# A change to a kernel

A Trainium2 kernel in raw Bass. Each change is traced through the code before it is run; then its result is given, and at the end why.

## The inputs

From the reference program:

~~~python
D_MODEL = 2048
BATCH = 1
SEQ = 256
DEPTH = 1
GRID_W = 64
CTX_LEN = 256
D_MIX = D_MODEL
GDN_HEADS = 8
GDN_DK = 128
GDN_DV = 128
GDN_W = GDN_HEADS * GDN_DV
FOURIER_W = D_MIX - GDN_W
FOURIER_GROUPS = 8
FOURIER_GC = FOURIER_W // FOURIER_GROUPS
CONV_K = 5
CHUNK = 64
D_FF = 5632
N_MOD = 9
RMS_EPS = 1e-6
L2_EPS = 1e-6
DT_MIN = 1e-3
DT_MAX = 1e-1
P_IN = 4 * GDN_W + 4 * GDN_HEADS + FOURIER_W
kernel_name = 'hybrid_gdn_fnet_macaron_prefix'
_drawn_inputs = setup_inputs
def setup_inputs(seed: int = 0) -> dict:
    key = jax.random.key(seed)
    ks = jax.random.split(key, 24)
    f32 = jnp.float32
    nrm = lambda kk, shape, fan: jax.random.normal(kk, shape, f32) * (fan ** -0.5)
    gain = lambda kk, shape: 1.0 + 0.02 * jax.random.normal(kk, shape, f32)
    dt = jnp.exp(jax.random.uniform(ks[14], (DEPTH, 2, GDN_HEADS), f32, math.log(DT_MIN), math.log(DT_MAX)))
    return {
        'x': jax.random.normal(ks[0], (BATCH, SEQ, D_MODEL), f32),
        'c': jax.random.normal(ks[1], (BATCH, D_MODEL), f32),
        'ctx': jax.random.normal(ks[2], (BATCH, CTX_LEN, D_MODEL), f32),
        'c_ctx': jax.random.normal(ks[3], (D_MODEL,), f32),
        'w_mod': 0.5 * nrm(ks[4], (DEPTH, D_MODEL, N_MOD * D_MODEL), D_MODEL),
        'b_mod': 0.02 * jax.random.normal(ks[5], (DEPTH, N_MOD * D_MODEL), f32),
        'g_pre': gain(ks[6], (DEPTH, 3, D_MODEL)),
        'g_post': gain(ks[7], (DEPTH, 3, D_MODEL)),
        'w1_gate': nrm(ks[8], (DEPTH, D_MODEL, D_FF), D_MODEL),
        'w1_up': nrm(ks[9], (DEPTH, D_MODEL, D_FF), D_MODEL),
        'w1_down': nrm(ks[10], (DEPTH, D_FF, D_MODEL), D_FF),
        'w_in': nrm(ks[11], (DEPTH, D_MODEL, P_IN), D_MODEL),
        'conv_w': nrm(ks[12], (DEPTH, CONV_K, 3 * GDN_W), CONV_K),
        'a_log': jnp.log(jax.random.uniform(ks[13], (DEPTH, 2, GDN_HEADS), f32, 1.0, 16.0)),
        'dt_bias': dt + jnp.log(-jnp.expm1(-dt)),
        'g_onorm': gain(ks[15], (DEPTH, GDN_DV)),
        'w_out': nrm(ks[16], (DEPTH, D_MIX, D_MODEL), D_MIX),
        'w2_gate': nrm(ks[17], (DEPTH, D_MODEL, D_FF), D_MODEL),
        'w2_up': nrm(ks[18], (DEPTH, D_MODEL, D_FF), D_MODEL),
        'w2_down': nrm(ks[19], (DEPTH, D_FF, D_MODEL), D_FF),
    }
def setup_inputs(seed=0):
    import zlib
    import numpy as np
    out = dict(_drawn_inputs(seed))
    spreads = {}
    factors = {'c_ctx': 3.379, 'g_pre': 5.954, 'g_post': 7.649, 'g_onorm': 8.0}
    for name, (base, spread) in spreads.items():
        noise = np.random.default_rng([zlib.crc32(name.encode()), seed]).standard_normal(out[name].shape)
        drawn = base * np.exp(spread * noise) if base else spread * noise
        out[name] = __import__('jax').numpy.asarray(drawn.astype(out[name].dtype))
    for name, factor in factors.items():
        out[name] = (out[name] * factor).astype(out[name].dtype)
    return out
~~~

## The kernel

This version passes the check below. Parts that the changes do not touch are left out, as marked.

~~~python
from contextlib import ExitStack
import numpy as np
import concourse.bass as bass
from concourse import mybir
F32 = mybir.dt.float32
F32R = mybir.dt.float32r
ALU = mybir.AluOpType
ACT = mybir.ActivationFunctionType
ds = bass.ds
P = 128
D = 2048
KT = D // P
CTX = 256
SEQ = 256
TOK = CTX + SEQ
DFF = 5632
HEADS = 8
GROUP = 512
ROUNDS = DFF // GROUP
GT = GROUP // P
N_MOD = 9
CHUNK = 64
STEPS = TOK // CHUNK
LSTEPS = SEQ // CHUNK
# ... lines 25 to 27 left out
RAW_SLOTS = 4
UNIT = 1024
PART_SLOTS = 4
# ... lines 31 to 36 left out
PAT_B = "w" * 12
PAT_IN = "w" * 4
# ... lines 39 to 42 left out
        self.pos = before.pos + before.iters * len(before.pattern) if before else 0
        self.weight = before.weight + before.iters * before.pattern.count("w") if before else 0
        self.iters, self.pattern = iters, pattern
        self.at = [n for n, c in enumerate(pattern) if c == "w"]
# ... lines 47 to 55 left out
S_F = Segment(S_Z, 2, PAT_IN)
S_OUT = Segment(S_F, 4, PAT_IN)
S_F2 = Segment(S_OUT, ROUNDS - 1, PAT_B)
S_F2L = Segment(S_F2, 1, PAT_B)
N_FULL = 4
N_PAIR = 10
N_EARLY = 5
C2_COLS = (N_PAIR - N_EARLY) * CHUNK + 2 * P + 4 * SEQ
# ... lines 64 to 75 left out
def shape_constants():
# ... lines 77 to 94 left out
    c2 = np.concatenate([x.astype(np.float64) for x in masks] + [np.cos(pc), np.sin(pc), cos_t, sin_t], 1)
    return c1, c2.astype(np.float32)
def build_layer(nc, x, c, ctx, c_ctx, w_mod, b_mod, g_pre, g_post, w1_gate, w1_up, w1_down, w_in, conv_w,
                a_log, dt_bias, g_onorm, w_out, w2_gate, w2_up, w2_down, const1, const2, out):
    with ExitStack() as es:
        R_XN = 16512
        R_ACC = R_XN + 65536
        R_H = R_ACC + 32768
        R_RAW = R_H + 16384
        R_PARTS = R_RAW + 32768
        R_TMP = R_PARTS + 32768
# ... lines 106 to 108 left out
        def sb(name, shape, offset, dt=F32):
            size = int(np.prod(shape[1:])) * 4
            assert offset % 32 == 0 and offset + size <= R_END, name
            return nc.alloc_sbuf_tensor_at(name, shape, dt, offset=offset)
        class Bump:
            def __init__(self, at, end):
                self.at, self.end = at, end
            def __call__(self, name, shape, dt=F32):
                t = sb(name, shape, self.at, dt)
                self.at += (int(np.prod(shape[1:])) * 4 + 31) // 32 * 32
                assert self.at <= self.end, name
                return t
        raw = sb("raw", [P, RAW_SLOTS, 2 * UNIT], R_RAW)
        parts = sb("parts", [P, PART_SLOTS, 2, UNIT], R_PARTS, F32R)
        xn = sb("xn", [P, 2, KT, TOK], R_XN, F32R)
        xn2 = sb("xn2", [P, 2, KT, SEQ], R_XN, F32R)
# ... lines 125 to 166 left out
        conv_rows = sb("conv_rows", [24, TAPS, P], R_H)
        R_LATE = cb.at
        masks4 = cb("masks4", [P, N_FULL, P])
        sc_all = cb("sc_all", [P, N_SC, HEADS, STEPS])
        cpad = sb("cpad", [P, KT, 32], R_LATE)
        mod_row = sb("mod_row", [P, 512], R_LATE)
        cs = sb("cs", [P, KT, 2], R_LATE + 2048)
# ... lines 174 to 195 stand in the diff
        qg = rx("qg", [P, 2, 2, LSTEPS, CHUNK])
        wT = rx("wT", [P, STEPS, P])
        vt = rx("vt", [P, STEPS, P])
        u_buf = rx("u_buf", [P, 2, P])
# ... lines 200 to 207 left out
        early = sb("early", [P, N_EARLY, CHUNK], R_LATE + 4 * P)
# ... lines 209 to 219 left out
        dft_t = c2[:, C_DFT + 2 * P:].rearrange("p (f t n) -> p f t n", f=2, t=2)
# ... lines 221 to 224 left out
        GR_AT, YS_AT = (32, 48, 64), (0, 8, 12)
# ... lines 226 to 228 left out
            return a[:, n, :] if r == 0 else a[:, 2 * n:2 * n + 2, :]
        def slot_of(n, r):
            return wk[:, n % 4, :] if r == 0 else wk[:, n % 4, :].rearrange("p (e c) -> p e c", e=2)
        def half_of(r, n, h):
# ... lines 233 to 238 stand in the diff
            return 16 * G if N == TOK else 16 * ROUNDS + 4 * (G - ROUNDS)
        def tiles_done(G, N):
            return 12 * G if N == TOK else 12 * ROUNDS + 2 * (G - ROUNDS)
        WIDE_BANKS = (2, 6)
# ... lines 243 to 248 left out
        def every(m):
            return m.unsqueeze(1).to_broadcast([P, STEPS, m.shape[1]])
# ... lines 251 to 263 left out
        ps = es.enter_context(nc.psum_tensor("ps", [P, 8, 512], F32))
# ... lines 265 to 268 left out
        raw_landed = [sem(f"raw_landed{n}") for n in range(RAW_SLOTS)]
        raw_free = [sem(f"raw_free{n}") for n in range(RAW_SLOTS)]
        hi_ready = sem("hi_ready")
        even_ready = sem("even_ready")
        units_done = sem("units_done")
# ... lines 274 to 281 left out
        coef_ok, y_scaled, ln_ok, acc3_zero = sem("coef_ok"), sem("y_scaled"), sem("ln_ok"), sem("acc3_zero")
# ... lines 283 to 286 left out
        def chunk_src(w, rows, r0, n_rows, col, n_cols):
            return w[0].rearrange("(k p) n -> p k n", p=P)[:, ds(r0, n_rows), ds(col, n_cols)]
        mod_half, scaled_ctx = sem("mod_half"), sem("scaled_ctx")
        xt_ok, pick_ok, mac_ctx, mod_mm = sem("xt_ok"), sem("pick_ok"), sem("mac_ctx"), sem("mod_mm")
        PER = {
# ... lines 292 to 301 left out
        hs = {k: sem(k) for k in PER}
# ... lines 303 to 310 left out
        class Head:
            def __init__(self, eng, h):
                self.eng, self.h = eng, h
            def wait(self, name, n=None):
                self.eng.wait_ge(hs[name], self.h * PER[name] + (PER[name] if n is None else n))
            def last(self, *names):
                self.ago(1, *names)
            def ago(self, back_by, *names):
                if self.h >= back_by:
                    for name in names:
                        self.eng.wait_ge(hs[name], (self.h - back_by + 1) * PER[name])
# ... lines 322 to 325 left out
        def _(sp):
            def load(seg, i, n, src):
                p = seg.pos + n
                slot, lap = p % RAW_SLOTS, p // RAW_SLOTS
                per = len(seg.pattern) // RAW_SLOTS
                sp.wait_ge(raw_free[slot], per * i + lap + 1)
                k = src.shape[1] if len(src.shape) == 3 else 1
                dst = raw[:, slot, :].rearrange("p (k n) -> p k n", k=k)
                sp.dma_start(dst, src).then_inc(raw_landed[slot], 16)
# ... lines 335 to 356 left out
            for t in range(4):
                src = (ctx if t < 2 else x)[0, (t % 2) * P:(t % 2 + 1) * P, :]
                sp.dma_start(x_in[:, t, :], src).then_inc(x_landed[t], 16)
# ... lines 360 to 373 left out
            with sp.Fori(0, S_A2.iters) as i:
                load_round(S_A2, i, i + 7, i + 5, w1_gate, w1_up, w1_down)
            with sp.Fori(0, S_KV.iters) as i:
                load_pairs(S_KV, i, w_in, 1024)
            load(S_AB, 0, 0, chunk_src(w_in, D, 0, KT, 4096, P))
            with sp.Fori(0, 2) as i:
                load_pairs(S_Q, i, w_in, 0)
            with sp.Fori(0, 2) as i:
                load_pairs(S_Z, i, w_in, 3072)
            with sp.Fori(0, 2) as i:
                load_pairs(S_F, i, w_in, 4096 + 4 * HEADS)
            for slot in range(RAW_SLOTS):
# ... lines 386 to 397 stand in the diff
            for n in range(4):
                t, c0 = n // 2, 1024 * (n % 2)
                sp.wait_ge(out_ok, n + 1)
                sp.dma_start(out[0, t * P:(t + 1) * P, c0:c0 + 1024], acc3[:, t, c0:c0 + 1024]).then_inc(out_sem, 16)
            sp.wait_ge(out_sem, 64)
        @block.gpsimd
        def _(pool):
            for n in range(RAW_SLOTS):
                pool.sem_inc(raw_free[n], 1)
            pool.sem_inc(units_done, PART_SLOTS)
# ... lines 408 to 415 left out
            def gain_in(n, dst):
                pool.wait_ge(row_out, 16 * max(2, n + 1))
                pool.dma_start(dst, gain_rows[n:n + 1, :].to_broadcast([P, D])).then_inc(gr_ok, 16)
            gain_out(0, 0, 4)
            gain_out(1, 1, 4)
            pool.wait_ge(units_done, PART_SLOTS + 2 * S_KV.weight - 8)
# ... lines 422 to 436 left out
            pool.wait_ge(units_done, PART_SLOTS + 2 * S_OUT.weight)
# ... lines 438 to 442 left out
            pool.wait_ge(hs["qk_mm"], HEADS)
            gain_in(2, gr_mid[:])
            pool.wait_ge(y_scaled, YS_AT[2])
# ... lines 446 to 448 left out
        def gates_act(act, part):
# ... lines 450 to 461 left out
                act.wait_ge(A["ab_m"], 1)
                nc.scalar.activation(ab_ln, ab_ln, ACT.Exp).then_inc(A["ab_me"], 1)
            if part == 3:
# ... lines 465 to 471 stand in the diff
                nc.scalar.activation(flat(d_mat[:]), ps[:, B_A, :], ACT.Exp).then_inc(hs["e_exp"], 1)
            def transposed(a):
                a.wait("nT_mm")
                a.ago(2, "y_mm", "s_half")
                nc.scalar.activation(flat(n_T[:, a.h % 2]), ps[:, B_B, :], ACT.Copy).then_inc(hs["nT_ok"], 1)
            def values(m, g):
                m.wait("vT", g + 1)
                m.last("vt_mm")
                for c_ in range(4):
                    nc.scalar.activation(vb[:, 4 * g + c_, :], ps[:, B_A, P * c_:P * c_ + P], ACT.Copy,
# ... lines 482 to 488 left out
            def query_decays(m):
                m.wait("dT_mm")
                m.last("p_half")
                nc.scalar.activation(flat(dT[:]), ps[:, B_A, 0:SEQ], ACT.Exp).then_inc(hs["dT_exp"], 1)
            def fnet_mid(m):
                m.wait("f_a")
                m.last("f_b")
                nc.scalar.activation(flat(f_mid[:]), ps[:, B_A, :], ACT.Copy).then_inc(hs["f_mid_ok"], 1)
# ... lines 497 to 500 left out
            def w_out_of(m):
                m.wait("w_mm")
                m.last("oT_mm")
                for half, rows in enumerate(HALVES):
                    nc.scalar.activation(wT[:, :, rows],
                                         ps[:, B_XT + half, :].rearrange("p (s c) -> p s c", c=CHUNK),
                                         ACT.Copy).then_inc(hs["w_ok"], 1)
            def vt_out_of(m, g):
                m.wait("vt_mm", g + 1)
                m.last("u_ok")
                nc.scalar.activation(flat(grp(vt, g)), ps[:, (B_Y, B_XT)[g], :], ACT.Copy).then_inc(hs["vt_ok"], 1)
# ... lines 512 to 522 left out
            def out_hi(b):
                b.wait("o_n2")
                nc.scalar.activation(flat(xn2[:, 0, b.h:b.h + 1, :]), o_out[:], ACT.Copy).then_inc(hs["o_hi"], 1)
            act.wait_ge(norm_ok, 2 * HEADS)
            for i in range(-1, HEADS + 1):
# ... lines 528 to 536 left out
                if a:
                    transposed(a)
                if m:
                    values(m, 0)
# ... lines 541 to 548 stand in the diff
                    fnet_hi(m)
                    w_out_of(m)
                    vt_out_of(m, 0)
                    vt_out_of(m, 1)
            last = Head(act, HEADS - 1)
# ... lines 554 to 556 left out
        def _(act):
            def split_hi(seg, i, j, b):
                n = len(seg.pattern) if j == len(seg.at) else seg.at[j]
                p = seg.pos + n
                w = seg.weight + j
                slot, lap = p % RAW_SLOTS, p // RAW_SLOTS
                unit = 2 * w + b
                if b == 0:
                    act.wait_ge(raw_landed[slot], 16 * (lap + 1) + 16 * (len(seg.pattern) // RAW_SLOTS) * i)
                act.wait_ge(units_done, unit + 1 + 2 * len(seg.at) * i)
                nc.scalar.activation(parts[:, unit % PART_SLOTS, 0, :], raw[:, slot, b * UNIT:(b + 1) * UNIT],
                                     ACT.Copy).then_inc(hi_ready, 1)
# ... lines 569 to 577 left out
            def ffn_round(seg, i, G, N, gpart, row=None, last=False, j0=0, sums=None, early=False):
                ubase = PART_SLOTS + 2 * (seg.weight + j0) + 2 * len(seg.at) * i
                for u in range(24):
                    if u in (8, 16):
                        s = u // 8 - 1
                        act.wait_ge(h_ok, 2 * G + s + 2)
                        nc.scalar.activation(gpart[:, 0, 2 * s:2 * s + 2, :], h_f32[:, :, 0:N],
                                             ACT.Copy).then_inc(h_hi, 1)
# ... lines 586 to 590 left out
                    if u in (4, 12):
# ... lines 592 to 596 left out
                        else:
                            act.wait_ge(units_done, ubase + u)
# ... lines 599 to 602 left out
                    if row is not None and u == 20:
                        act.wait_ge(mod_mm, row - 1)
                        act.wait_ge(mod_ok, row + 7)
                        nc.scalar.activation(mod_row[:], ps[:, 7, :], ACT.Copy).then_inc(mod_copied, 1)
# ... lines 607 to 609 left out
            def first_copy(q, r):
                p = S_ST.pos + S_ST.mods[8 * q + 4 * r + 3]
                act.wait_ge(raw_free[p % RAW_SLOTS], p // RAW_SLOTS + 2)
                if q:
                    act.wait_ge(mod_T, 2 * (q - 1) + r + 1)
                nc.scalar.activation(mod_row_st[:, r, :], ps[:, 6 + r, :], ACT.Copy).then_inc(mod_copied, 1)
            def first_round():
                for s in range(2):
                    if s == 0:
                        act.wait_ge(units_done, PART_SLOTS + 2 * S_R0.weight)
                        nc.scalar.activation(silu_g[:], ps[:, 0:2, :], ACT.Silu).then_inc(silu_ok, 1)
                for u in range(16):
                    if u in (4, 8):
                        s = u // 4 - 1
                        act.wait_ge(h_ok, s + 2)
                        nc.scalar.activation(h_parts[:, 0, 2 * s:2 * s + 2, :], h_f32[:], ACT.Copy).then_inc(h_hi, 1)
# ... lines 626 to 634 left out
            act.dma_start(vec_rows[:, V_BMOD:V_BMOD + N_MOD, :],
                          b_mod[0].rearrange("(v k p) -> k v p", p=P, k=KT)).then_inc(vec_in, 16)
# ... lines 637 to 678 left out
            def inv_root(n, num, total, logs, roots):
# ... lines 680 to 682 left out
                nc.scalar.activation(logs[:, 0:num], total[:, 0:num], ACT.Ln, scale=1.0 / D, bias=eps_b).then_inc(ln_ok, 1)
                act.wait_ge(ln_ok, n - 1)
                nc.scalar.activation(roots[:, 0:num], logs[:, 0:num], ACT.Exp, scale=-0.5).then_inc(rb_ok, 1)
            def norms(r, num, dst, next_units):
# ... lines 687 to 698 left out
                def hi(n):
                    act.wait_ge(v_dv if n % 2 else v_ok, (VD_AT if n % 2 else V_AT)[r] + 2 * (n // 2) + 2)
                    nc.scalar.activation(item(dst[:, 0], r, n), slot_of(n, r), ACT.Copy).then_inc(v_hi, 1)
# ... lines 702 to 725 left out
            def evict(n, N):
# ... lines 727 to 733 left out
                if n >= CONV_PAIRS:
                    t = 2 * (n - KV_PAIRS)
                    nc.scalar.activation(qzf[:, t:t + 2, :], ps[:, bank:bank + 2, 0:N],
                                         ACT.Silu if n < Z_PAIRS else ACT.Copy).then_inc(proj_copied, 1)
# ... lines 738 to 755 left out
            for n, (seg, i, pr) in enumerate(PROJ):
                N = TOK if n < KV_PAIRS else SEQ
                if n == KV_PAIRS:
                    act.wait_ge(xn_ok, 2 * KT)
# ... lines 760 to 772 left out
                            norm_root(v // 2 - 1)
                act.wait_ge(units_done, PART_SLOTS + 2 * seg.weight + 8 * i + 4 * pr + 4)
                evict(n, N)
                if n == KV_PAIRS - 1:
# ... lines 777 to 797 stand in the diff
            ffn_round(S_F2, 0, ROUNDS, SEQ, h2_parts, early=True)
            with act.Fori(1, S_F2.iters) as i:
                ffn_round(S_F2, i, i + ROUNDS, SEQ, h2_parts)
            ffn_round(S_F2L, 0, 2 * ROUNDS - 1, SEQ, h2_parts, last=True, sums=(2, acc3))
            inv_root(6, 2, sum_y, ln_y, r_y)
        def gates_dve(dve, part):
            A = ab_sem
            if part == 0:
                dve.wait_ge(units_done, PART_SLOTS + 2 * S_Q.weight)
# ... lines 807 to 830 left out
            if part == 5:
                dve.wait_ge(A["abT"], 1)
                for n in range(2):
                    tr = ps[:, 7, 256 * n:256 * n + 256].rearrange("p (s a h) -> p a h s", a=4, h=HEADS)
# ... lines 835 to 837 left out
                            .then_inc(A["abT_ok"], 1)
            if part == 6:
                dve.wait_ge(A["gexp"], 1)
                nc.vector.tensor_tensor(sc_all[:, K_BG].rearrange("p h s -> p (h s)"),
# ... lines 842 to 848 stand in the diff
                hd = Head(dve, h)
                hd.ago(2, "dT_mm")
                nc.vector.tensor_tensor(gm[:, h % 2], every(P_STRICT),
                                        sc_all[:, K_G, h, :].unsqueeze(2).to_broadcast([P, STEPS, CHUNK]), ALU.mult)\
                    .then_inc(hs["gm_ok"], 1)
            def chunk_half(a):
                a.wait("e_exp")
                a.wait("kk_mm")
                a.last("nT_mm")
# ... lines 858 to 866 left out
            def start_S(a):
# ... lines 868 to 870 left out
                nc.vector.tensor_tensor(S, n_T[:, a.h % 2], every(M1T), ALU.mult).then_inc(hs["s_half"], 1)
# ... lines 872 to 883 left out
            def level_Y(m, lv):
                m.wait("y_mm", lv + 1)
                nc.vector.tensor_tensor(g_Y[:], ps[:, B_Y, :].rearrange("p (s c) -> p s c", c=CHUNK), every(LEVEL[lv]),
                                        ALU.mult).then_inc(hs["y_ok"], 1)
            def level_T(m, lv):
                m.wait("s_ok", lv + 1)
                nc.vector.transpose(flat(g_T[:, m.h % 2]), flat(g_S[:, m.h % 2])).then_inc(hs["t_ok"], 1)
            def level_S(m, lv):
                m.wait("x_mm", lv + 1)
                if lv:
                    m.wait("s_ok", lv)
# ... lines 895 to 897 left out
                nc.vector.tensor_tensor(S, S, ps[:, B_X, :], ALU.subtract).then_inc(hs["s_ok"], 1)
            def query_gates(m):
# ... lines 900 to 902 left out
                nc.vector.tensor_tensor(qg[:, m.h % 2], gam_row[:],
                                        q4.unsqueeze(1).to_broadcast([P, 2, LSTEPS, CHUNK]), ALU.mult)\
                    .then_inc(hs["qg_ok"], 1)
# ... lines 906 to 909 left out
            def query_matrix(m):
# ... lines 911 to 913 left out
                for rows, t, src in ((low, slice(0, 4), p_h[low]), (high, slice(0, 3), p_h[high, 2::-1, :]),
                                     (high, slice(3, 4), p_h[high, 3:4, :])):
                    nc.vector.tensor_tensor(pT[rows, m.h % 2, t, rows], src,
                                            P_INCL[rows].unsqueeze(1).to_broadcast([CHUNK, src.shape[1], CHUNK]),
                                            ALU.mult).then_inc(hs["p_ok"], 1)
            def fnet_out(m):
                m.wait("f_b")
                m.last("f_hi")
                nc.vector.tensor_copy(f_out[:], ps[:, B_B, 0:SEQ]).then_inc(hs["f_v"], 1)
            def fnet_lo(m):
                m.wait("f_hi")
                row = flat(xn2[:, 0, m.h + HEADS:m.h + HEADS + 1, :]).bitcast(F32)
                nc.vector.tensor_tensor(flat(xn2[:, 1, m.h + HEADS:m.h + HEADS + 1, :]), f_out[:], row, ALU.subtract)\
                    .then_inc(hs["f_lo"], 1)
# ... lines 928 to 949 left out
            def output_lo(b):
                b.wait("o_hi")
                nc.vector.tensor_tensor(flat(xn2[:, 1, b.h:b.h + 1, :]), o_out[:],
                                        flat(xn2[:, 0, b.h:b.h + 1, :]).bitcast(F32), ALU.subtract)\
                    .then_inc(hs["o_lo"], 1)
            dve.wait_ge(units_done, PART_SLOTS + 2 * S_OUT.weight)
            dve.wait_ge(norm_ok, 2 * HEADS)
# ... lines 957 to 961 left out
            for i in range(-1, HEADS + 1):
                a, m, b = heads_of(dve, i)
                was = Head(dve, i - 2) if i >= 2 else None
                if b:
                    b.wait("vt_ok")
                if i == HEADS:
                    scan_state(b, 0)
                    output(was)
# ... lines 970 to 979 stand in the diff
                if a:
                    chunk_half(a)
                if b:
# ... lines 983 to 1043 left out
                if b:
                    scan_u(b, 7)
                if i + 2 < HEADS:
                    gates(i + 2)
# ... lines 1048 to 1053 stand in the diff
            own_n = [0]
            def link(ins):
                ins.then_inc(own, 1)
                own_n[0] += 1
                dve.wait_ge(own, own_n[0])
            def split_lo(seg, i, j, b):
                n = len(seg.pattern) if j == len(seg.at) else seg.at[j]
                p = seg.pos + n
                w = seg.weight + j
                slot = p % RAW_SLOTS
                unit = 2 * w + b
                pslot = unit % PART_SLOTS
                dve.wait_ge(hi_ready, unit + 1 + 2 * len(seg.at) * i)
# ... lines 1067 to 1075 stand in the diff
                dve.wait_ge(raw_landed[slot], 16 * (p // RAW_SLOTS + 1) + 16 * per * i)
                if k:
                    p_was = seg.pos + seg.mods[n - 1]
                    dve.wait_ge(raw_free[p_was % RAW_SLOTS], p_was // RAW_SLOTS + 2 + per * i)
                for s in range(0 if both else 1, 2):
                    if k == 0:
                        ins = nc.vector.tensor_scalar(macc[:, s, :], raw[:, slot, :], cs[:, k, s:s + 1], None, ALU.mult)
                    else:
                        ins = nc.vector.scalar_tensor_tensor(macc[:, s, :], raw[:, slot, :], cs[:, k, s:s + 1],
                                                             macc[:, s, :], ALU.mult, ALU.add)
                    ins.then_inc(raw_free[slot] if s else mac_ctx, 1)
            def first_round():
                ubase = PART_SLOTS + 2 * S_R0.weight
                for u in range(16):
                    if u in (4, 8):
                        s = u // 4 - 1
                        dve.wait_ge(units_done, ubase + u)
# ... lines 1093 to 1100 left out
                    if u >= 8 and u % 2:
                        j = (u - 9) // 2
                        for t in range(4):
                            if t < 3:
                                dve.wait_ge(down_tile, 3 * j + t + 1)
                            else:
                                dve.wait_ge(units_done, ubase + u + 1)
                            nc.vector.tensor_copy(acc[:, t, 512 * j:512 * j + 512], ps[:, down_bank(4, j, t), :])\
                                .then_inc(down_added, 1)
            def scale_rows(r, N, a, j, pairs=None):
                tiles = N // P
                cols = slice(512 * j, 512 * j + 512)
                for s in range(tiles // 2) if pairs is None else pairs:
                    dve.wait_ge(gr_ok, GR_AT[r])
                    dve.wait_ge(sq_ok, SQ_Y[r] + tiles * j + 2 * s + 2)
                    nc.vector.tensor_tensor(a[:, 2 * s:2 * s + 2, cols], a[:, 2 * s:2 * s + 2, cols],
                                            gr[:, s, cols].unsqueeze(1).to_broadcast([P, 2, 512]), ALU.mult)\
                        .then_inc(y_scaled, 1)
            def ffn_round(seg, i, G, N, gpart, a, row=None, last=False, j0=0, per=0, k0=0, rows=None, early=False):
                ubase = PART_SLOTS + 2 * (seg.weight + j0) + 2 * len(seg.at) * i
                for u in range(24):
                    if u in (4, 12) and N == SEQ:
                        s = u // 12
                        dve.wait_ge(units_done, ubase + u)
                        dve.wait_ge(h_ok, 2 * G + s + 1)
                        nc.vector.tensor_reduce(silu_g[:, :, 0:N], halves(4 * s), axis=mybir.AxisListType.X, op=ALU.add).then_inc(g_sum, 1)
                    if u in (8, 16):
                        s = u // 8 - 1
                        dve.wait_ge(units_done, ubase + u)
# ... lines 1130 to 1152 left out
                    if u >= 16 and u % 2:
                        j, tiles = (u - 17) // 2, N // P
                        cols = slice(512 * j, 512 * j + 512)
                        if tiles == 2:
                            if j % 2:
                                for e in range(2):
                                    if e == 0:
                                        dve.wait_ge(down_tile, tiles_done(G, N) + j // 2 + 1)
                                    else:
                                        dve.wait_ge(units_done, ubase + u + 1)
# ... lines 1163 to 1167 left out
                        for t in range(tiles):
                            if t < tiles - 1:
                                dve.wait_ge(down_tile, tiles_done(G, N) + (tiles - 1) * j + t + 1)
                            else:
                                dve.wait_ge(units_done, ubase + u + 1)
# ... lines 1173 to 1267 left out
            def residual(r, num, a, resid, dst_rows, done):
                for n in range(2 * num):
                    t, cols = n // 2, slice(1024 * (n % 2), 1024 * (n % 2) + 1024)
                    nc.vector.scalar_tensor_tensor(dst_rows[t][:, cols], a[:, t, cols], r_y[:, t:t + 1],
                                                   resid[:, t, cols], ALU.mult, ALU.add).then_inc(done, 1)
            def norms(r, num, a, resid, dst, next_units):
# ... lines 1274 to 1279 left out
                dve.wait_ge(y_scaled, YS_AT[r + 1])
# ... lines 1281 to 1308 left out
            def conv(n, q):
# ... lines 1310 to 1313 left out
                pos = 0
                for e in range(2):
# ... lines 1316 to 1319 left out
                    for span in range(0 if n < KV_PAIRS else 1, 2):
# ... lines 1321 to 1328 left out
                        if q:
                            dve.wait_ge(conv_op, before + (q - 1) * per + pos + 1)
# ... lines 1331 to 1340 left out
            for n, (seg, i, pr) in enumerate(PROJ):
                for uu in range(4):
                    u = 4 * pr + uu
                    if (n < len(PROJ) - 1 or uu < 2) and not (n == 0 and uu < 2):
                        split_lo(seg, i, u // 2 + 1, u % 2)
# ... lines 1346 to 1350 left out
                    if v >= 3 and v % 2:
                        norm_scale(v // 2 - 1)
                if n == KV_PAIRS - 1:
                    for b in range(2):
# ... lines 1355 to 1364 stand in the diff
                nc.vector.tensor_tensor(y2[:, :, cols], ps[:, 2 * (q % 2):2 * (q % 2) + 2, :],
                                        gr_mid[:, cols].unsqueeze(1).to_broadcast([P, 2, 512]), ALU.mult)\
                    .then_inc(y_scaled, 1)
            norms(1, 2, y2, x1, xn2, lambda b: split_lo(S_F2, 0, 1, b))
            dve.wait_ge(acc3_zero, 1)
            ffn_round(S_F2, 0, ROUNDS, SEQ, h2_parts, acc3, early=True)
            with dve.Fori(1, S_F2.iters) as i:
                ffn_round(S_F2, i, i + ROUNDS, SEQ, h2_parts, acc3)
# ... lines 1373 to 1377 left out
            dve.wait_ge(y_scaled, YS_AT[2] + 4)
            dve.wait_ge(rb_ok, 6)
            residual(2, 2, acc3, y2, [acc3[:, 0, :], acc3[:, 1, :]], out_ok)
        def gates_pe(pe, part):
# ... lines 1382 to 1395 left out
            if part == 1:
                pe.wait_ge(A["abT_ok"], 4)
                pe.wait_ge(masks_in, 16)
                g_all = sc_all[:, K_G].rearrange("p h s -> p (h s)")
# ... lines 1400 to 1406 stand in the diff
                ins.then_inc(hs[name], 1)
            def pair_mm(bank, col, lhsT, rhs, width=CHUNK):
                for rows in HALVES:
                    last = mm(ps[rows, bank, col:col + width], lhsT[rows], rhs[rows])
                return last
            def decay_sums(a):
# ... lines 1413 to 1415 left out
                inc(mm(ps[:, B_A, :], INCL, flat(gm[:, a.h % 2])), "e_mm")
# ... lines 1417 to 1486 left out
            def y_level(m, lv):
                if lv:
                    m.wait("t_ok", lv)
                    m.wait("y_ok", lv)
# ... lines 1491 to 1497 left out
            def x_level(m, lv):
                m.wait("y_ok", lv + 1)
                if lv:
                    m.wait("s_ok", lv)
# ... lines 1502 to 1506 left out
            def solve_w(m):
                m.wait("s_ok")
# ... lines 1509 to 1516 left out
            def solve_v(m, g):
                m.wait("vb_ok")
                if g:
                    m.wait("w_ok")
# ... lines 1521 to 1526 left out
            def scan_read(b, s):
# ... lines 1528 to 1530 left out
                if s >= 4:
                    t = s - 4
                    if t == 0:
                        b.wait("qg_ok")
# ... lines 1535 to 1538 left out
            def scan_write(b, s):
# ... lines 1540 to 1542 left out
                else:
                    b.wait("vt_ok")
                    b.wait("w_ok")
# ... lines 1546 to 1551 left out
                if s >= 4:
                    t = s - 4
                    b.wait("p_ok")
# ... lines 1555 to 1564 left out
            pe.wait_ge(norm_ok, 2 * HEADS)
            pe.wait_ge(nln_ok, 2 * HEADS)
            pe.wait_ge(tile_ok, CONV_PAIRS)
            pe.wait_ge(proj_copied, len(PROJ) - CONV_PAIRS)
            for i in range(-1, HEADS + 1):
# ... lines 1570 to 1572 left out
                    products_k(a)
                if b:
                    scan_write(b, 0)
                if not m:
# ... lines 1577 to 1585 stand in the diff
                if b:
                    scan_read(b, 1)
                token_k(m, 0, a)
                x_level(m, 0)
# ... lines 1590 to 1639 left out
        def _(pe):
            def mm(o, lhsT, rhs, start, stop):
                return nc.tensor.matmul(o, lhsT, rhs, start=start, stop=stop)
            def unit_ready(seg, i, j, b):
                p = seg.pos + seg.at[j]
                w = seg.weight + j
                if b == 0:
                    pe.wait_ge(even_ready, w + 1 + len(seg.at) * i)
                else:
                    pe.wait_ge(raw_free[p % RAW_SLOTS], p // RAW_SLOTS + 2 + (len(seg.pattern) // RAW_SLOTS) * i)
                return (2 * w + b) % PART_SLOTS
            def three(o, slot, c0, act_hi, act_lo, start, stop):
                w_hi, w_lo = parts[:, slot, 0, c0:c0 + P], parts[:, slot, 1, c0:c0 + P]
# ... lines 1653 to 1655 left out
            def side_by_side(bank, slot, c0, act, k, start, stop):
                w_hi, w_lo = parts[:, slot, 0, c0:c0 + P], parts[:, slot, 1, c0:c0 + P]
                mm(ps[:, bank, :].rearrange("p (e n) -> p e n", e=2), w_hi, act[:, :, k, :], start, False)
                return mm(ps[:, bank, 0:SEQ], w_lo, act[:, 0, k, :], False, stop)
            def wide_unit(seg, i, j, b, banks, N, a, twin=False):
# ... lines 1661 to 1669 left out
                last.then_inc(units_done, 1)
            def first_products(q, r, e):
                p = S_ST.pos + S_ST.mods[8 * q + 4 * r + e]
                slot = p % RAW_SLOTS
                pe.wait_ge(raw_landed[slot], 16 * (p // RAW_SLOTS + 1))
# ... lines 1675 to 1710 left out
            def down_unit(seg, i, j, jj, b, G, N, hp, first=False):
# ... lines 1712 to 1719 left out
                for t in range(tiles):
# ... lines 1721 to 1723 left out
                    for kk in range(2):
                        k = 2 * b + kk
                        h_hi_, h_lo_ = hp[:, 0, k, P * t:P * t + P], hp[:, 1, k, P * t:P * t + P]
                        w_hi, w_lo = (parts[:, slot, e, 512 * kk:512 * kk + 512] for e in range(2))
# ... lines 1728 to 1733 left out
            def wide_down(seg, i, j, jp, k, G, hp):
# ... lines 1735 to 1738 left out
                for e in range(2):
                    if jp and k == 0:
                        pe.wait_ge(down_added, added(G, SEQ) + e + 2)
                    for t in range(2):
                        o = ps[:, WIDE_BANKS[e] + t, :]
                        h_hi_, h_lo_ = hp[:, 0, k, P * t:P * t + P], hp[:, 1, k, P * t:P * t + P]
                        w_hi, w_lo = (parts[:, slot, x_, 512 * e:512 * e + 512] for x_ in range(2))
# ... lines 1746 to 1853 left out
            for n, (seg, i, pr) in enumerate(PROJ):
# ... lines 1855 to 1875 left out
                if n == KV_PAIRS - 1:
                    for b in range(2):
                        slot = unit_ready(S_AB, 0, 0, b)
                        for kk in range(8):
# ... lines 1880 to 1903 stand in the diff
                ffn_round(S_F2, i, i + ROUNDS, SEQ, xn2, h2_parts)
            ffn_round(S_F2L, 0, 2 * ROUNDS - 1, SEQ, xn2, h2_parts)
    return nc
_INS = ["x", "c", "ctx", "c_ctx", "w_mod", "b_mod", "g_pre", "g_post", "w1_gate", "w1_up", "w1_down", "w_in",
        "conv_w", "a_log", "dt_bias", "g_onorm", "w_out", "w2_gate", "w2_up", "w2_down"]
# ... lines 1909 to 1924 left out
~~~

## The check

Each version is built for the chip and then run in the instruction-level simulator with its race detector on. The run must end, and the outputs must be finite and agree with the reference within bounds. A version can fail by a data race, a semaphore race, a deadlock, NaN or inf, wrong values, a read of memory that it has not written, or a refusal by the build. The simulator fills memory that was never written with NaN and refuses most reads of bytes that still belong to an earlier tile. The race detector takes semaphore waits and drains, with what follows from them, as order. Queue order serves between TensorE's matmuls and transposes, except in the row-tile case below; on another engine it does not order a compute instruction's write after an earlier compute instruction's read, whatever the distance. It also counts as data races, when nothing orders them, two engines on one PSUM bank and 32-partition quadrant, reads included; two matmuls from different row tiles of one tiling mode into one bank and quadrant; and two Pool instructions in which different Q7 cores both read or both write the same 16 partitions, the cores being counted from each operand's start partition. A wait on an engine's compute instruction covers its earlier compute instructions. Most reads of SBUF or PSUM bytes last written under another tensor's name are refused, padding included.

## Change 1, to the kernel above

~~~diff
--- before.py
+++ after.py
@@ -174,22 +174,26 @@
         pick = sb("pick", [P, 2, 32], R_LATE + 3072)
         fold = sb("fold", [P, 2], R_LATE + 3072 + 256)
         ident, ones = c1[:, 0:P], c1[:, P:2 * P]
-        ra = Bump(R_RAW, R_PARTS)
-        c2 = ra("c2", [P, C2_COLS])
+        slot_bytes = 8 * UNIT
+        ra = Bump(R_RAW, R_RAW + slot_bytes)
         g_T = ra("g_T", [P, 2, STEPS, CHUNK])
         g_S = ra("g_S", [P, 2, STEPS, CHUNK])
-        g_Y = ra("g_Y", [P, STEPS, CHUNK])
-        rp = Bump(R_PARTS, R_TMP)
+        c2 = sb("c2", [P, C2_COLS], R_RAW + 3 * slot_bytes)
+        rp = Bump(R_PARTS, R_PARTS + slot_bytes)
+        n_T = rp("n_T", [P, 2, STEPS, CHUNK])
+        g_Y = rp("g_Y", [P, STEPS, CHUNK])
+        rp = Bump(R_PARTS + slot_bytes, R_PARTS + 2 * slot_bytes)
         kbg = rp("kbg", [P, STEPS, P])
         vb = rp("vb", [P, STEPS, P])
+        rp = Bump(R_PARTS + 2 * slot_bytes, R_PARTS + 3 * slot_bytes)
+        gm = rp("gm", [P, 2, STEPS, CHUNK])
+        strict_b = rp("strict_b", [P, STEPS, CHUNK])
+        gam_row = rp("gam_row", [P, 2, LSTEPS, CHUNK])
+        rp = Bump(R_PARTS + 3 * slot_bytes, R_TMP)
         n_mat = rp("n_mat", [P, STEPS, CHUNK])
         d_mat = rp("d_mat", [P, STEPS, CHUNK])
-        n_T = rp("n_T", [P, 2, STEPS, CHUNK])
-        strict_b = rp("strict_b", [P, STEPS, CHUNK])
-        gm = rp("gm", [P, 2, STEPS, CHUNK])
         dT = rp("dT", [P, LSTEPS, CHUNK])
         p_h = rp("p_h", [P, LSTEPS, CHUNK])
-        gam_row = rp("gam_row", [P, 2, LSTEPS, CHUNK])
         rx = Bump(R_XN + 32768, R_ACC)
         kd = rx("kd", [P, 2, STEPS, P])
         pT = rx("pT", [P, 2, LSTEPS, P])
@@ -233,6 +237,11 @@
             return (n, h) if r == 0 else (2 * n + h, 1)
         def rows_of(r):
             return [acc[:, 0, :], acc[:, 1, :], x1[:, 0, :], x1[:, 1, :]] if r == 0 else [y2[:, 0, :], y2[:, 1, :]]
+        OUT_ORDER = [(0, 2), (0, 3), (1, 2), (1, 3), (0, 0), (0, 1), (1, 0), (1, 1)] + [(2 + n // 4, n % 4) for n in range(8)]
+        OUT_LAST = {11: 0, 15: 1, 23: 2, 31: 3}
+        OUT_AHEAD = 10
+        def out_unit(n):
+            return (S_OUT, n // 8, n // 2 % 4, n % 2) if n < 32 else (S_F2, 0, 0, n % 2)
         def down_bank(tiles, jj, t):
             return (2, 3, 6, 4)[t]
         def added(G, N):
@@ -386,12 +395,13 @@
                 p = S_OUT.pos + (slot - S_OUT.pos) % RAW_SLOTS
                 sp.wait_ge(raw_free[slot], p // RAW_SLOTS + 1)
             sp.dma_start(c2[:], const2[:, N_FULL * P + N_EARLY * CHUNK:]).then_inc(c2_in, 16)
-            sp.wait_ge(hs["vt_mm"], HEADS * PER["vt_mm"])
-            sp.wait_ge(hs["s_ok"], HEADS * PER["s_ok"])
-            sp.wait_ge(hs["p_ok"], HEADS * PER["p_ok"])
-            with sp.Fori(0, S_OUT.iters) as i:
-                for j in range(4):
-                    load(S_OUT, i, j, chunk_src(w_out, D, 4 * j, 4, 512 * i, 512))
+            for n, (q, kq) in enumerate(OUT_ORDER):
+                if n == 2:
+                    sp.wait_ge(hs["y_ok"], HEADS * PER["y_ok"])
+                    sp.wait_ge(hs["f_b"], HEADS * PER["f_b"])
+                if n == 3:
+                    sp.wait_ge(hs["vt_mm"], HEADS * PER["vt_mm"])
+                load(S_OUT, n // 4, n % 4, chunk_src(w_out, D, 4 * kq, 4, 512 * q, 512))
             with sp.Fori(0, S_F2.iters) as i:
                 load_round(S_F2, i, i, None, w2_gate, w2_up, w2_down)
             load_round(S_F2L, 0, ROUNDS - 1, None, w2_gate, w2_up, w2_down)
@@ -465,7 +475,7 @@
                 act.wait_ge(A["gcum"], 1)
                 nc.scalar.activation(sc_all[:, K_GAMMA:N_SC].rearrange("p k h s -> p (k h s)"),
                                      ps[:, 6, 0:256], ACT.Exp).then_inc(A["gexp"], 1)
-        def mixer_act(act, split_first):
+        def mixer_act(act, split_out):
             def decays(a):
                 a.wait("e_mm")
                 a.last("n_half")
@@ -541,8 +551,19 @@
                     gamma_rows(m)
                     values(m, 1)
                     fnet_mid(m)
+                if i == HEADS - 1:
+                    act.wait_ge(hs["qg_ok"], HEADS)
+                    act.wait_ge(hs["p_ok"], HEADS * PER["p_ok"])
+                    act.wait_ge(hs["nT_mm"], HEADS)
+                    act.wait_ge(hs["dT_mm"], HEADS)
+                    split_out(0)
+                    split_out(1)
                 if i == HEADS:
-                    split_first()
+                    act.wait_ge(hs["x_mm"], HEADS * PER["x_mm"])
+                    split_out(2)
+                    act.wait_ge(hs["vt_mm"], HEADS * PER["vt_mm"])
+                    for n in range(3, OUT_AHEAD):
+                        split_out(n)
                 if b:
                     out_squares(b)
                 if m:
@@ -777,21 +798,13 @@
                     for b in range(2):
                         split_hi(S_AB, 0, 1, b)
             norm_root(HEADS - 1)
-            def split_first():
-                act.wait_ge(hs["p_ok"], HEADS * PER["p_ok"])
-                act.wait_ge(hs["qg_ok"], HEADS)
-                act.wait_ge(hs["vt_mm"], HEADS * PER["vt_mm"])
-                for b in range(2):
-                    unit = 2 * S_OUT.weight + b
-                    act.wait_ge(raw_landed[S_OUT.pos % RAW_SLOTS], 16 * (S_OUT.pos // RAW_SLOTS + 1))
-                    nc.scalar.activation(parts[:, unit % PART_SLOTS, 0, :],
-                                         raw[:, S_OUT.pos % RAW_SLOTS, b * UNIT:(b + 1) * UNIT],
-                                         ACT.Copy).then_inc(hi_ready, 1)
-            mixer_act(act, split_first)
-            for q in range(4):
-                for u in range(8):
-                    split_hi(S_OUT, q, u // 2 + 1, u % 2)
-                act.wait_ge(units_done, PART_SLOTS + 2 * S_OUT.weight + 8 * (q + 1))
+            mixer_act(act, lambda n: split_hi(*out_unit(n)))
+            for n in range(OUT_AHEAD, 34):
+                split_hi(*out_unit(n))
+                q = OUT_LAST.get(n - 4 if n < 33 else 31)
+                if q is None:
+                    continue
+                act.wait_ge(units_done, PART_SLOTS + 2 * S_OUT.weight + (12, 16, 24, 32)[q])
                 for t in range(2):
                     square(SQ_Y[1] + 2 * q + t, ps[:, 2 * (q % 2) + t, :], st_y[:, t, q:q + 1])
             norms(1, 2, xn2, lambda b: split_hi(S_F2, 0, 1, b))
@@ -842,7 +855,7 @@
                                         sc_all[:, K_BETA].rearrange("p h s -> p (h s)"),
                                         sc_all[:, K_GAMMA].rearrange("p h s -> p (h s)"), ALU.mult)\
                     .then_inc(A["ab_bg"], 1)
-        def mixer_dve(dve, split_first):
+        def mixer_dve(dve, split_out):
             def coef(m, k, g):
                 return sc_all[:, k, m.h, 4 * g:4 * g + 4].unsqueeze(2).to_broadcast([P, 4, P])
             def gates(h):
@@ -970,10 +983,11 @@
                     output_lo(was)
                     for s in range(1, STEPS):
                         scan_u(b, s)
+                        if s == 1:
+                            split_out(2)
                         if s < STEPS - 1:
                             scan_state(b, s)
-                        if s == 2:
-                            split_first()
+                        split_out(s + 2)
                     output(b)
                     output_lo(b)
                     continue
@@ -1048,6 +1062,9 @@
                 level_S(m, 4)
                 fnet_out(m)
                 fnet_lo(m)
+                if i == HEADS - 1:
+                    split_out(0)
+                    split_out(1)
         @block.vector
         def _(dve):
             own = sem("dve_own")
@@ -1067,9 +1084,6 @@
                 nc.vector.tensor_tensor(parts[:, pslot, 1, :], raw[:, slot, b * UNIT:(b + 1) * UNIT],
                                         parts[:, pslot, 0, :].bitcast(F32), ALU.subtract)\
                     .then_inc(raw_free[slot] if b else even_ready, 1)
-            def split_first(seg):
-                for b in range(2):
-                    split_lo(seg, 0, 0, b)
             def mac(seg, i, n, k, both):
                 p = seg.pos + seg.mods[n]
                 slot, per = p % RAW_SLOTS, len(seg.pattern) // RAW_SLOTS
@@ -1355,10 +1369,12 @@
                         split_lo(S_AB, 0, 1, b)
             norm_scale(HEADS - 1)
             coefs(1)
-            mixer_dve(dve, lambda: split_first(S_OUT))
-            for q in range(4):
-                for u in range(8):
-                    split_lo(S_OUT, q, u // 2 + 1, u % 2)
+            mixer_dve(dve, lambda n: split_lo(*out_unit(n)))
+            for n in range(OUT_AHEAD, 34):
+                split_lo(*out_unit(n))
+                q = OUT_LAST.get(n - 4 if n < 33 else 31)
+                if q is None:
+                    continue
                 cols = slice(512 * q, 512 * q + 512)
                 dve.wait_ge(gr_ok, GR_AT[1])
                 dve.wait_ge(sq_ok, SQ_Y[1] + 2 * q + 2)
@@ -1400,7 +1416,7 @@
                 for n, m_ in enumerate(mask):
                     last = nc.tensor.matmul(ps[:, 6, 64 * n:64 * n + 64], m_, g_all, start=True, stop=True)
                 last.then_inc(A["gcum"], 1)
-        def mixer_pe(pe):
+        def mixer_pe(pe, out_products):
             def mm(o, lhsT, rhs, start=True, stop=True):
                 return nc.tensor.matmul(o, lhsT, rhs, start=start, stop=stop)
             def inc(ins, name):
@@ -1577,9 +1593,16 @@
                     if a:
                         transposed(a, None)
                     else:
+                        b.wait("w_ok")
+                        done = 7
+                        out_products(0, done)
                         for s in range(1, STEPS):
                             scan_read(b, s)
+                            out_products(done, done + 5)
                             scan_write(b, s)
+                            out_products(done + 5, min(96, done + 13))
+                            done = min(96, done + 13)
+                        out_products(done, 96)
                         out_sums(b)
                     continue
                 y_level(m, 0)
@@ -1880,24 +1903,30 @@
                             k = 8 * b + kk
                             last = three(ps[:, 6, :], slot, P * kk, xn[:, 0, k, :], xn[:, 1, k, :], k == 0, k == KT - 1)
                         last.then_inc(units_done, 1)
-            mixer_pe(pe)
-            pe.wait_ge(hs["o_lo"], HEADS)
-            pe.wait_ge(hs["f_lo"], HEADS)
-            for q in range(4):
-                if q >= 2:
-                    pe.wait_ge(y_scaled, YS_AT[1] + q - 1)
-                for u in range(8):
-                    slot = unit_ready(S_OUT, q, u // 2, u % 2)
-                    for t in range(2):
-                        o = ps[:, 2 * (q % 2) + t, :]
-                        for kk in range(2):
-                            k = 2 * u + kk
-                            a_hi, a_lo = xn2[:, 0, k, P * t:P * t + P], xn2[:, 1, k, P * t:P * t + P]
-                            w_hi, w_lo = (parts[:, slot, e, 512 * kk:512 * kk + 512] for e in range(2))
-                            mm(o, a_hi, w_hi, k == 0, False)
-                            mm(o, a_hi, w_lo, False, False)
-                            last = mm(o, a_lo, w_hi, False, k == KT - 1)
-                    last.then_inc(units_done, 1)
+            def out_products(first, last_):
+                for n in range(first, last_):
+                    unit, at = n // 12, n % 12
+                    q, kq = OUT_ORDER[unit // 2]
+                    k0 = 4 * kq + 2 * (unit % 2)
+                    slot = (2 * S_OUT.weight + unit) % PART_SLOTS
+                    if at == 0:
+                        unit_ready(*out_unit(unit))
+                        if k0 >= HEADS:
+                            pe.wait_ge(hs["f_lo"], k0 - HEADS + 2)
+                        else:
+                            pe.wait_ge(hs["o_lo"], k0 + 2)
+                        if unit in (16, 24):
+                            pe.wait_ge(y_scaled, YS_AT[1] + q - 1)
+                    t, kk, term = at // 6, at // 3 % 2, at % 3
+                    k = k0 + kk
+                    lhsT = xn2[:, 1 if term == 2 else 0, k, P * t:P * t + P]
+                    rhs = parts[:, slot, 1 if term == 1 else 0, 512 * kk:512 * kk + 512]
+                    begins, ends = (8, 7) if q < 2 else (0, KT - 1)
+                    last = mm(ps[:, 2 * (q % 2) + t, :], lhsT, rhs, k == begins and term == 0, k == ends and term == 2)
+                    if at == 11:
+                        last.then_inc(units_done, 1)
+            mixer_pe(pe, out_products)
+            out_products(96, 384)
             pe.wait_ge(y_scaled, YS_AT[1] + 4)
             ffn_round(S_F2, 0, ROUNDS, SEQ, xn2, h2_parts, follow=XN_AT[1])
             with pe.Fori(1, S_F2.iters) as i:
~~~

### Trace

1. The hunks in order.
   - Layout: `g_T`, `g_S` in raw slot 0; `c2` in raw slot 3; `n_T`, `g_Y` in parts slot 0; `kbg`, `vb` in slot 1; `gm`, `strict_b`, `gam_row` in slot 2; `n_mat`, `d_mat`, `dT`, `p_h` in slot 3.
   - New tables `OUT_ORDER`, `OUT_LAST`, `OUT_AHEAD`, and `out_unit`.
   - SP: 16 unrolled `w_out` loads, waits at n=2 (`y_ok`, `f_b`) and n=3 (`vt_mm`); the block wait on `vt_mm`, `s_ok`, `p_ok` is gone.
   - ACT: splits 0,1 at i=7, splits 2..9 at i=8, then 10..33 with squares.
   - DVE: splits 0,1 at the end of i=7, 2..9 in the last scan, the rest in a loop.
   - PE: `out_products` interleaved with the last scan on banks 0..3, then 96..384; waits per unit replace `o_lo`/`f_lo` HEADS.

2. Space. `slot_bytes` is 8192. Raw slot 0: 4096+4096=8192. `c2`: 320+256+1024=1600 columns, 6400 bytes. Parts slot 0: 4096+2048=6144. Slot 1: 8192. Slot 2: 4096+2048+2048=8192. Slot 3: 2048+2048+1024+1024=6144. Every `Bump` assert holds.

3. Which slots do the new units hit? The segment table is partly left out. `S_AB` is loaded as one chunk, which suggests `S_OUT.pos % 4 = 1` and an odd `S_OUT.weight`. Then loads 0..3 go to raw slots 1,2,3,0 and units 0..3 to parts slots 2,3,0,1. The new waits fit exactly that map: n=2 waits for the readers of `c2`, n=3 for those of `g_T`/`g_S`.

4. Raw loads. Loads 0 and 1 touch raw slots with no printed mixer tensor left in them. Load 2 overwrites `c2`: `y_ok` is the level-mask reader and `f_b` the DFT reader. Could `P_INCL` lie in `c2`, read by `query_matrix` under `p_ok`, whose wait was dropped? Five pair masks are in `c2` and five in `early`, and the level masks run 0 to 4, which would fill `c2`. If not, a `y_ok` wait still covers earlier DVE instructions. The mask assignment is left out. Load 3: `vt_mm` follows `m.wait("s_ok")` in `solve_w` on PE, and `y_level` waits `t_ok`, so the DVE transposes reading `g_S` and the PE readers are ordered.

5. ACT split 0 writes the hi half of slot 2, 4096 bytes, which is `gm`. Its last reader by `hd.ago(2, "dT_mm")` is `dT_mm`, and `act.wait_ge(hs["dT_mm"], HEADS)` stands before it. Split 1 hi covers `n_mat` and `d_mat`: `nT_mm` HEADS covers PE's read, and the DVE reads precede it. DVE's lo halves cover `strict_b`, `gam_row`, then `dT`, `p_h`. DVE queue order does not serve for its own earlier reads, but `split_lo` waits `hi_ready`, and ACT raised that after `qg_ok` and all of `p_ok`, which cover earlier DVE instructions. Ordered through ACT.

6. Unit 2: hi over `n_T`, lo over `g_Y`. ACT waits all `x_mm`; `x_level` waits `y_ok`, whose cover includes `s_half`. Unit 3: `kbg` and `vb` are read by `w_mm` and `vt_mm`; ACT waits all of `vt_mm` first. Both halves close.

7. Can the ACT wait at i=7 stall for ever? ACT needs `p_ok` of head 7 before its `out_squares(6)`. On DVE the visible end of the body is `scan_u(b, 7)`, `gates`, `level_S(m, 4)`, `fnet_out`, `fnet_lo`, so `query_matrix` is earlier than `scan_u(6,7)`. `out_sums(6)` needs the squares of the finished scan and so comes later; anything `p_ok` needs cannot sit behind it. DVE's `fnet_lo(7)` needs `f_hi`, which ACT issues after the splits, and DVE's splits come after that. No cycle.

8. Last scan, PE product counts. Before s=1: 7. s=1: 12 before the write, 20 after. s=2: 25/33. s=3: 38/46. s=4: 51/59. s=5: 64/72. s=6: 77/85. s=7: 90/96. Unit starts are multiples of 12. Before `scan_write(2)` unit 2 is needed: DVE splits it right after `scan_u(b,1)`. Before write 3, unit 3: split at the end of s=1. Before writes 4, 5, 6, 7, units 4, 5, 6, 7: split at the ends of s=2, 3, 4, 5, which need writes 2, 3, 4, 5 only. The special `if s == 1: split_out(2)` is what makes write 2 reachable.

9. Slot reuse: unit n's hi waits until PE has finished n-4. Split 8 needs unit 4 (product 59, done at s=4), split 9 needs unit 5 (71, done at s=5). ACT finishes split 9 before `out_squares(7)`, which needs the scan anyway. No deadlock.

10. Product order. q=0 has units 0..3 and 8..11, q=1 has 4..7 and 12..15, q=2 16..23, q=3 24..31: `OUT_LAST` and the waits 12,16,24,32 match. The loop trigger gives n=15, 19, 27 and 33. `begins, ends` is (8,7) for q<2: unit 0 starts k=8, unit 11 ends k=7. Each t has its own bank, so one `start` does not clear the other group's bits. Unit 16 overwrites banks 0,1 after `y_scaled` +1, unit 24 banks 2,3 after +2. `rhs` columns 512*kk match two rows per unit.

11. Operand readiness. `f_lo` at k0-8+2 covers rows k0 and k0+1; `o_lo` at k0+2 likewise, and each lo follows its hi. Units 32,33 map to `S_F2` j=0 with i=0, the same global units as the old `j == len(seg.at)` branch.

12. PSUM banks 0..3 during the last scan. Do readers from head 7 remain? `b.wait("w_ok")` precedes the products; ACT issues `fnet_hi(m)` ahead of `w_out_of(m)`, and `f_hi` needs `f_v`, so DVE's read of `B_B` is done. `scan_write(b, 0)` shows waits on `vt_ok` and `w_ok`, covering the ACT reads of `B_Y` and `B_XT`. Level reads end with `s_ok`, before `w_mm`. The remaining question is whether the scan or `out_sums` banks lie in 0..3: the Trainium skill states that a `first_mm` clears a bank's bits, so an `out_sums` there would spoil an open group, and an ACT or DVE read there would collide. The `B_*` numbers and `out_sums` are left out. A, B, X, Y as 0..3, with XT and the scan above, would fit.

13. Weighing. No fault follows from the printed lines; layout, waits and counts agree with each other. The riskiest new access is PE's early writing of banks 0..3 while the last scan is open, closed for head 7's readers by the waits on `vt_ok` and `w_ok`, with the scan's own banks unseen. A bank conflict is the leading alternative. Forecast: it passes.

Verdict before the run: it passes the check (chance of passing: 70 in 100).

### Result

The version passed the check. It also gave the right result on a Trainium2 chip.

## Why change 1 passed

A near version deadlocked:

~~~text
DeadlockException: Deadlock detected!
simulate(): machine quiescent with 16 timeline(s) still parked — deadlock:
  Core 0: DVE waits for ACT, ACT waits for DVE.
  The program has branches, so an instruction said to be still to come may never run.
  Core 0: DVE is stuck at I-5837 (TensorTensor, kernel.py:1083): hi_ready (Sem117) is 348 and must be >= 349. ACT I-2606 (Activation, kernel.py:588) would add 1, but comes 2 instructions after I-2602, where ACT is stuck; 101 more instructions would add to it.
[cut]
~~~

From that version to this one:

~~~diff
--- before.py
+++ after.py
@@ -980,9 +980,10 @@
                 if i == HEADS:
                     scan_state(b, 0)
-                    split_out(2)
                     output(was)
                     output_lo(was)
                     for s in range(1, STEPS):
                         scan_u(b, s)
+                        if s == 1:
+                            split_out(2)
                         if s < STEPS - 1:
                             scan_state(b, s)
~~~

The easiest place to break is the order of DVE and ACT around unit 2 in the last pass. `split_lo` on DVE waits for `hi_ready`, which ACT's `split_hi` raises. ACT runs in program order, so whatever ACT does first in that pass must not need DVE work queued behind that wait.

In the passing version DVE runs `output(was)` and `output_lo(was)`, then `scan_u(b, 1)`, and only then `if s == 1:` / `split_out(2)`. ACT's earlier work for head 6 is therefore served first.

The near version put `split_out(2)` ahead of `output(was)`. Its message has DVE at a TensorTensor with `hi_ready` at 348, needing 349. ACT would raise it at I-2606, but is stuck earlier at I-2602 on DVE. With `unit + 1` = 349, unit 348 is the third `S_OUT` unit, n=2, if `2 * S_OUT.weight` is 346. I-2602 is likely an output step for head 6, such as `out_hi`, with `b.wait("o_n2")`; the message does not name it, and its call site is left out.

The rule, from message and code: DVE must not wait for an ACT split that stands behind an ACT wait on later DVE work. The placement is also early enough: product 24, the first of unit 2, is issued before `scan_write(b, 2)`.

The trace in hindsight. Step 8 decided it, but only from the late side: it showed `split_out(2)` precedes the second write. No step asked whether ACT could reach split 2 before DVE ran `output(was)`, the near version's cycle.

Step 9 is false in "Split 8 needs unit 4 (product 59, done at s=4)". The s=4 call ends with `range(51, 59)`, so product 59 is issued at s=5, before that write. DVE's split 8 comes at s=6, so no cycle follows.

Step 3's guess of an odd weight agrees with the message: 346 is 2 × 173. Step 4's mask placement and step 12's bank numbers rested on left-out lines; the pass shows no conflict detected there, not which banks they are.

To carry over. When work split between two engines is moved into another loop's tail, check for each new wait both the latest point its consumer allows and what the producing engine must finish first, including its waits on the waiting engine's later instructions.
